# Start-up of the first layer and hand-over from the mixer's output projection to the feed-forward phase, rescheduled across ACT, Pool, PE and DVE

A Trainium2 kernel in raw Bass, reviewed for correctness before it was run.

## The reference

~~~python
import math
import jax, jax.numpy as jnp
from jax import lax
import numpy as np
D_MODEL = 1024
BATCH = 1
SEQ = 1024
DEPTH = 2
CHUNK = 64
D_MIX = D_MODEL
M_HEADS = 4
M_HEAD_DIM = 128
M_WIDTH = M_HEADS * M_HEAD_DIM
CONV_K = 4
A_HEADS = 8
A_KV_HEADS = 2
A_HEAD_DIM = 64
A_WIDTH = A_HEADS * A_HEAD_DIM
A_KV_WIDTH = A_KV_HEADS * A_HEAD_DIM
WINDOW = 128
WIN_CHUNKS = WINDOW // CHUNK
ROPE_THETA = 10000.0
D_FF = 4 * D_MODEL
EPS = 1e-6
SPLIT_SIZES = (M_WIDTH, M_WIDTH, M_WIDTH, M_HEADS, M_HEADS, M_WIDTH, A_WIDTH, A_KV_WIDTH, A_KV_WIDTH)
P_IN = sum(SPLIT_SIZES)
kernel_name = 'hymba_mlstm_swa_block'
def _rmsnorm(x, g):
    xf = x.astype(jnp.float32)
    y = xf * lax.rsqrt(jnp.mean(xf * xf, axis=-1, keepdims=True) + EPS)
    return (y * g.astype(jnp.float32)).astype(x.dtype)
def _rope(x, pos):
    half = x.shape[-1] // 2
    inv = jnp.power(ROPE_THETA, -jnp.arange(half, dtype=jnp.float32) / half)
    ang = pos.astype(jnp.float32)[:, None] * inv[None, :]
    cos = jnp.cos(ang)[None, :, None, :]
    sin = jnp.sin(ang)[None, :, None, :]
    xf = x.astype(jnp.float32)
    x1, x2 = xf[..., :half], xf[..., half:]
    return jnp.concatenate([x1 * cos - x2 * sin, x2 * cos + x1 * sin], axis=-1).astype(x.dtype)
def _causal_dwconv(u, w, b):
    C = u.shape[-1]
    y = lax.conv_general_dilated(u, w[:, None, :], window_strides=(1,), padding=[(CONV_K - 1, 0)],
                                 dimension_numbers=('NWC', 'WIO', 'NWC'), feature_group_count=C)
    return y + b
def _mlstm_chunkwise(q, k, v, i_pre, f_pre):
    B, S, H, d = q.shape
    L = CHUNK
    NC = S // L
    f32 = jnp.float32
    def to_chunks(t):
        return t.astype(f32).reshape(B, NC, L, H, -1).transpose(0, 3, 1, 2, 4)
    qc = to_chunks(q)
    kc = to_chunks(k) * (1.0 / math.sqrt(d))
    vc = to_chunks(v)
    log_f = jax.nn.log_sigmoid(to_chunks(f_pre[..., None])[..., 0])
    log_i = to_chunks(i_pre[..., None])[..., 0]
    b = jnp.cumsum(log_f, axis=-1)
    g = b[..., -1]
    a = g[..., None] - b + log_i
    m_loc = jnp.max(a, axis=-1)
    w = jnp.exp(a - m_loc[..., None])
    kw = kc * w[..., None]
    kv = jnp.einsum('bhcsk,bhcsv->bhckv', kw, vc)
    ksum = jnp.sum(kw, axis=3)
    def step(carry, inp):
        C, n, m = carry
        g_c, m_c, kv_c, ks_c = inp
        m_new = jnp.maximum(g_c + m, m_c)
        s_old = jnp.exp(g_c + m - m_new)
        s_new = jnp.exp(m_c - m_new)
        C_new = s_old[..., None, None] * C + s_new[..., None, None] * kv_c
        n_new = s_old[..., None] * n + s_new[..., None] * ks_c
        return (C_new, n_new, m_new), (C, n, m)
    init = (jnp.zeros((B, H, d, d), f32), jnp.zeros((B, H, d), f32), jnp.zeros((B, H), f32))
    xs = (jnp.moveaxis(g, 2, 0), jnp.moveaxis(m_loc, 2, 0), jnp.moveaxis(kv, 2, 0), jnp.moveaxis(ksum, 2, 0))
    _, (C_prev, n_prev, m_prev) = lax.scan(step, init, xs)
    C_prev = jnp.moveaxis(C_prev, 0, 2)
    n_prev = jnp.moveaxis(n_prev, 0, 2)
    m_prev = jnp.moveaxis(m_prev, 0, 2)
    causal = jnp.tril(jnp.ones((L, L), dtype=bool))
    Dm = b[..., :, None] - b[..., None, :] + log_i[..., None, :]
    Dm = jnp.where(causal, Dm, -jnp.inf)
    inter = b + m_prev[..., None]
    m_t = jnp.maximum(inter, jnp.max(Dm, axis=-1))
    Wd = jnp.exp(Dm - m_t[..., None]) * jnp.einsum('bhctd,bhcsd->bhcts', qc, kc)
    s_inter = jnp.exp(inter - m_t)
    num = s_inter[..., None] * jnp.einsum('bhctk,bhckv->bhctv', qc, C_prev) + jnp.einsum('bhcts,bhcsv->bhctv', Wd, vc)
    den = s_inter * jnp.einsum('bhctk,bhck->bhct', qc, n_prev) + jnp.sum(Wd, axis=-1)
    h = num / jnp.maximum(jnp.abs(den), jnp.exp(-m_t))[..., None]
    return h.transpose(0, 2, 3, 1, 4).reshape(B, S, H, d).astype(q.dtype)
def _swa_sinks(q, k, v, sinks):
    B, S, Hq, dh = q.shape
    Hkv = k.shape[2]
    G = Hq // Hkv
    L = CHUNK
    NC = S // L
    pad = WIN_CHUNKS - 1
    qb = q.reshape(B, NC, L, Hkv, G, dh)
    kb = jnp.pad(k.reshape(B, NC, L, Hkv, dh), ((0, 0), (pad, 0), (0, 0), (0, 0), (0, 0)))
    vb = jnp.pad(v.reshape(B, NC, L, Hkv, dh), ((0, 0), (pad, 0), (0, 0), (0, 0), (0, 0)))
    k_band = jnp.concatenate([kb[:, j:j + NC] for j in range(WIN_CHUNKS)], axis=2)
    v_band = jnp.concatenate([vb[:, j:j + NC] for j in range(WIN_CHUNKS)], axis=2)
    key_chunk = jnp.arange(NC)[:, None] - pad + jnp.arange(WIN_CHUNKS)[None, :]
    valid = jnp.repeat(key_chunk >= 0, L, axis=1)
    s = jnp.einsum('bcqhgd,bckhd->bhgcqk', qb, k_band).astype(jnp.float32) * (A_HEAD_DIM ** -0.5)
    s = jnp.where(valid[None, None, None, :, None, :], s, -jnp.inf)
    sink = sinks.astype(jnp.float32).reshape(Hkv, G)[None, :, :, None, None, None]
    m = jnp.maximum(jnp.max(s, axis=-1, keepdims=True), sink)
    p = jnp.exp(s - m)
    p = p / (jnp.sum(p, axis=-1, keepdims=True) + jnp.exp(sink - m))
    out = jnp.einsum('bhgcqk,bckhd->bcqhgd', p, v_band.astype(jnp.float32))
    return out.reshape(B, S, Hq * dh).astype(q.dtype)
def setup_inputs(seed: int = 0) -> dict:
    key = jax.random.key(seed)
    ks = jax.random.split(key, 16)
    f32 = jnp.float32
    x = jax.random.normal(ks[0], (BATCH, SEQ, D_MODEL), f32)
    norm1_g = 1.0 + 0.02 * jax.random.normal(ks[1], (DEPTH, D_MODEL), f32)
    w_in = jax.random.normal(ks[2], (DEPTH, D_MODEL, P_IN), f32) * D_MODEL ** -0.5
    conv_w = jax.random.normal(ks[3], (DEPTH, CONV_K, 2 * M_WIDTH), f32) * CONV_K ** -0.5
    conv_b = 0.02 * jax.random.normal(ks[4], (DEPTH, 2 * M_WIDTH), f32)
    i_bias = 0.1 * jax.random.normal(ks[5], (DEPTH, M_HEADS), f32)
    f_bias = jnp.broadcast_to(jnp.linspace(3.0, 6.0, M_HEADS, dtype=f32), (DEPTH, M_HEADS)) + 0.1 * jax.random.normal(ks[6], (DEPTH, M_HEADS), f32)
    gate_b = jnp.concatenate([i_bias, f_bias], axis=-1)
    mlstm_norm_g = 1.0 + 0.02 * jax.random.normal(ks[7], (DEPTH, M_WIDTH), f32)
    q_norm_g = 1.0 + 0.02 * jax.random.normal(ks[8], (DEPTH, A_HEAD_DIM), f32)
    k_norm_g = 1.0 + 0.02 * jax.random.normal(ks[9], (DEPTH, A_HEAD_DIM), f32)
    sinks = 0.5 * jax.random.normal(ks[10], (DEPTH, A_HEADS), f32)
    w_out = jax.random.normal(ks[11], (DEPTH, D_MIX, D_MODEL), f32) * D_MIX ** -0.5
    norm2_g = 1.0 + 0.02 * jax.random.normal(ks[12], (DEPTH, D_MODEL), f32)
    w_ff1 = jax.random.normal(ks[13], (DEPTH, D_MODEL, D_FF), f32) * D_MODEL ** -0.5
    w_ff2 = jax.random.normal(ks[14], (DEPTH, D_FF, D_MODEL), f32) * D_FF ** -0.5
    return {'x': x, 'norm1_g': norm1_g, 'w_in': w_in, 'conv_w': conv_w, 'conv_b': conv_b,
            'gate_b': gate_b, 'mlstm_norm_g': mlstm_norm_g, 'q_norm_g': q_norm_g, 'k_norm_g': k_norm_g,
            'sinks': sinks, 'w_out': w_out, 'norm2_g': norm2_g, 'w_ff1': w_ff1, 'w_ff2': w_ff2}
def reference(x, norm1_g, w_in, conv_w, conv_b, gate_b, mlstm_norm_g, q_norm_g, k_norm_g, sinks, w_out, norm2_g, w_ff1, w_ff2):
    B, S, _ = x.shape
    pos = jnp.arange(S)
    split_idx = np.cumsum(np.array(SPLIT_SIZES))[:-1].tolist()
    for l in range(DEPTH):
        h = _rmsnorm(x, norm1_g[l])
        z = h @ w_in[l]
        mq, mk, mv, mi, mf, mo, aq, ak, av = jnp.split(z, split_idx, axis=-1)
        qk = jax.nn.silu(_causal_dwconv(jnp.concatenate([mq, mk], axis=-1), conv_w[l], conv_b[l]))
        mq, mk = qk[..., :M_WIDTH], qk[..., M_WIDTH:]
        i_pre = mi + gate_b[l, :M_HEADS]
        f_pre = mf + gate_b[l, M_HEADS:]
        hm = _mlstm_chunkwise(mq.reshape(B, S, M_HEADS, M_HEAD_DIM), mk.reshape(B, S, M_HEADS, M_HEAD_DIM),
                              mv.reshape(B, S, M_HEADS, M_HEAD_DIM), i_pre, f_pre)
        hm = _rmsnorm(hm, mlstm_norm_g[l].reshape(M_HEADS, M_HEAD_DIM)) * jax.nn.sigmoid(mo).reshape(B, S, M_HEADS, M_HEAD_DIM)
        hm = hm.reshape(B, S, M_WIDTH)
        aq = _rope(_rmsnorm(aq.reshape(B, S, A_HEADS, A_HEAD_DIM), q_norm_g[l]), pos)
        ak = _rope(_rmsnorm(ak.reshape(B, S, A_KV_HEADS, A_HEAD_DIM), k_norm_g[l]), pos)
        ha = _swa_sinks(aq, ak, av.reshape(B, S, A_KV_HEADS, A_HEAD_DIM), sinks[l])
        x = x + jnp.concatenate([hm, ha], axis=-1) @ w_out[l]
        h2 = _rmsnorm(x, norm2_g[l])
        x = x + jnp.square(jax.nn.relu(h2 @ w_ff1[l])) @ w_ff2[l]
    return x
_drawn_inputs = setup_inputs
def setup_inputs(seed=0):
    import zlib
    import numpy as np
    out = dict(_drawn_inputs(seed))
    spreads = {}
    factors = {'norm1_g': 3.334,
     'conv_b': 6.906,
     'mlstm_norm_g': 5.852,
     'q_norm_g': 8.0,
     'k_norm_g': 8.0,
     'sinks': 8.0}
    for name, (base, spread) in spreads.items():
        noise = np.random.default_rng([zlib.crc32(name.encode()), seed]).standard_normal(out[name].shape)
        drawn = base * np.exp(spread * noise) if base else spread * noise
        out[name] = __import__('jax').numpy.asarray(drawn.astype(out[name].dtype))
    for name, factor in factors.items():
        out[name] = (out[name] * factor).astype(out[name].dtype)
    return out
~~~

## The kernel before

This version passed the check below.

Parts that the change does not touch are left out, as marked.

~~~python
import math
from contextlib import ExitStack
import concourse.bass as bass
from concourse import mybir
F32 = mybir.dt.float32
F32R = mybir.dt.float32r
BF16 = mybir.dt.bfloat16
ALU = mybir.AluOpType
ACT = mybir.ActivationFunctionType
AX = mybir.AxisListType
P = 128
D = 1024
S = 1024
DEPTH = 2
NT = S // P
KT = D // P
MH = 4
AH, KVH, DH = 8, 2, 64
TAPS = 4
FF = 4 * D
CH = FF // 256
EPS = 1e-6
UA, UB, UC, UF = 10, 12, 8, 4 * CH
U = UA + UB + UC
HALVES = 2 * CH
GW = 258
ZG, ZA, ZV = 0, 8, 776
ZW = 5 * GW
GC, G0 = (264, 512, 512), (0, 264, 776)
ROWP = 64 + 64 + 8 + 8
PCOL = 8 * TAPS + 8 + 4
RING = 4
def trunk_kernel(nc, x, wtoken, wstream, rows, norm_g, cols, rope, consts, selector, out):
    LN_KAPPA = math.log(4.0 * math.sqrt(P))
    es = ExitStack()
    with es:
        def sem(name):
            return es.enter_context(nc.semaphore(name))
# ... lines 39 to 176 left out
        KB = 1024
# ... lines 178 to 199 left out
        ps = es.enter_context(nc.psum_tensor("ps", [P, 8, 512], F32))
        G, SB, TB, OB = 0, 2, 4, 6
        zD = nc.dram_tensor("zD", [NT, P, ZW], F32, kind="Internal").ap()
        rowD = nc.dram_tensor("rowD", [NT, 2, MH, P], F32, kind="Internal").ap()
        gD = nc.dram_tensor("gD", [MH, P, S], F32, kind="Internal").ap()
        aD = nc.dram_tensor("aD", [NT, P, 512], F32, kind="Internal").ap()
        uD = nc.dram_tensor("uD", [CH, 2, P, 7, 2, 256], F32, kind="Internal").ap()
# ... lines 207 to 229 left out
        b_p, b_es, b_pt, b_pa, b_pd, b_pv, b_den, b_rd, b_ctx, b_ct, b_at = [
            sem(f"b_{n}") for n in ("p", "es", "pt", "pa", "pd", "pv", "den", "rd", "ctx", "ct", "at")]
        b_ao = [sem(f"b_ao{b}") for b in range(2)]
        b_go = [sem(f"b_go{b}") for b in range(2)]
        b_g, b_ev, b_tap, b_cv, b_th, b_si, b_gs, b_pad = [
            sem(f"b_{n}") for n in ("g", "ev", "tap", "cv", "th", "si", "gs", "pad")]
        c_in = [sem(f"c_in{b}") for b in range(2)]
        c_xt = [sem(f"c_xt{b}") for b in range(2)]
        c_one, c_wl = sem("c_one"), sem("c_wl")
        r_st, c_msk, t_cp = sem("r_st"), sem("c_msk"), sem("t_cp")
        c_rin = [sem(f"c_rin{b}") for b in range(2)]
        c_st, c_kt, c_ks, c_p, c_wd, c_kw, c_scl = [sem(f"c_{n}") for n in ("st", "kt", "ks", "p", "wd", "kw", "scl")]
        c_num, c_kv, c_up, c_den, c_sq, c_rs, c_hn = [
            sem(f"c_{n}") for n in ("num", "kv", "up", "den", "sq", "rs", "hn")]
        c_ht, c_mix, c_mh, c_ml, c_op, c_x, c_ah, c_al = [sem(f"c_{n}") for n in ("ht", "mix", "mh", "ml", "op", "x", "ah", "al")]
        m1_raw = [sem(f"m1_raw{c}") for c in range(2)]
        m1_sum, m1_hi, m1_lo = [sem(f"m1_{n}") for n in ("sum", "hi", "lo")]
        m2_raw, m2_sum, m2_hi, m2_lo = [sem(f"m2_{n}") for n in ("raw", "sum", "hi", "lo")]
        t_sum, t_hi, t_lo = [sem(f"t_{n}") for n in ("sum", "hi", "lo")]
# ... lines 249 to 252 left out
        STD = 2
        ORD1, ORDZ = (1, 6, 5, 2, 7, 3, 4), (1, 2, 6, 5, 4, 7, 3)
        POS1, POSZ = {r: i for i, r in enumerate(ORD1)}, {r: i for i, r in enumerate(ORDZ)}
        X = 8
        SLOT = {2: 0, 1: 1, 6: 2, 5: 3, 4: 4, 7: 5, 3: 6, X: 7}
        PLAIN = ((1, 2, 7, 4), (6, 5, 3, X))
        FM, FW = 4 * STD + 7 * (CH - STD), 5 * (CH - STD) + 2
# ... lines 260 to 262 left out
        PARTS = ((4, 7), (0, 4))
        GR, YM = CH // 2, 7 * CH
# ... lines 265 to 268 left out
        LAST = CH // 2 - 1
        ROW = (4, 5, 6, 7, 0, 1, 2, 3)
        HEAD = (0, 1, 4, 5, 2, 3, 6, 7)
# ... lines 272 to 283 left out
        def out_split(eng, l, k):
            if k in (4, 6):
                eng.wait_ge(w_lo, l * U + (UA + UB + RING + {4: 1, 6: 2}[k]))
            else:
                eng.wait_ge(c_wl, l * 6 + {0: 1, 1: 2, 2: 3, 3: 4, 5: 5, 7: 6}[k])
# ... lines 289 to 292 left out
        def _(sp):
            sp.dma_start(ident[:], consts[0]).then_inc(s_const, 16)
            def unit_a(l, n, slot):
                sp.wait_ge(w_lo, l * U + max(n + 1, RING))
                sp.dma_start(raw[slot][:], wtoken[l, n]).then_inc(s_raw[slot], 16)
            def unit(l, n, slot):
                sp.wait_ge(w_lo, l * U + (n + 1))
                k = n - (UA + UB)
                at = n - UA if k < 0 else UB + ROW[k]
                sp.dma_start(raw[slot][:, 0:D], wstream[l, at]).then_inc(s_raw[slot], 16)
            for l in range(DEPTH):
                def load_par(l):
                    sp.dma_start(rowp[:], rows[l].partition_broadcast(P)).then_inc(s_par, 16)
                    sp.dma_start(pcol[:], cols[l]).then_inc(s_par, 16)
                    sp.dma_start(sel[:], selector).then_inc(s_par, 16)
                if l == 0:
                    sp.dma_start(gB[:], norm_g[l, 0].partition_broadcast(P)).then_inc(s_gain, 16)
                    for n in range(4):
                        unit_a(l, n, n)
                    for t in range(3, NT):
                        sp.dma_start(xs[:, t, :], x_t[t]).then_inc(s_x[t], 16)
                    load_par(l)
                    sp.dma_start(maskf[:], consts[2]).then_inc(s_mask, 16)
                    sp.dma_start(tri[:], consts[1]).then_inc(s_mask, 16)
                for n in range(RING, UA):
                    unit_a(l, n, n % RING)
                def load_qk(i, a):
                    sp.dma_start(zq[a][:], zD[i, :, ZA:ZA + 640]).then_inc(b_zq[a], 16)
                    sp.dma_start(ropeT[a][:], rope[i]).then_inc(b_zq[a], 16)
# ... lines 322 to 330 left out
                alone(sp)
                sp.dma_start(rowD[:, 0].rearrange("t h c -> h t c"), Mneg[:].rearrange("h (t c) -> h t c", c=P)).then_inc(r_st, 16)
                sp.wait_ge(a_eR, l + 1)
                alone(sp)
                sp.dma_start(rowD[:, 1].rearrange("t h c -> h t c"), eRow[:].rearrange("h (t c) -> h t c", c=P)).then_inc(r_st, 16)
                def load_v(i, a, first):
                    sp.dma_start(v1[a][:, :, 0:DH], zD[i, :, ZA + 640:ZV].rearrange("p (g d) -> p g d", d=DH)).then_inc(b_v[a], 16)
# ... lines 338 to 341 left out
                def load_b(j, last):
                    if not last:
                        for a in range(2):
                            T = l * NT + j * 2 + a
# ... lines 346 to 350 left out
                        for k in range(3):
                            s = (2 + k) % RING
                            sp.wait_ge(w_lo, l * U + (j * 3 + k) + (UA + RING + 1))
                            sp.dma_start(raw[s][:, 0:D], wstream[l, j * 3 + (k + 3)]).then_inc(s_raw[s], 16)
                        for a in range(2):
# ... lines 356 to 380 left out
                def load_rows(i, p):
                    sp.dma_start(rwB[p][:], rowD[i].partition_broadcast(P)).then_inc(c_rin[p], 16)
                sp.wait_ge(r_st, (l + 1) * 32)
                alone(sp)
                load_rows(0, 0); load_rows(1, 1)
# ... lines 386 to 411 left out
                def load_x(i, p, store):
                    sp.wait_ge(c_x, l * (2 * NT) + (i * 2 - 2))
                    alone(sp)
                    sp.dma_start(xt[1 - p][:], res_t[i - 1]).then_inc(c_xt[1 - p], 16)
# ... lines 416 to 435 left out
                sp.dma_start(gB[:], norm_g[l, 1].partition_broadcast(P)).then_inc(s_gain, 16)
                sp.wait_ge(w_lo, l * U + (UA + UB + RING + 2))
                alone(sp)
                sp.wait_ge(c_wl, l * 6 + 6)
# ... lines 440 to 579 left out
        BLOCK = ((0, 0, 0, 258), (1, 0, 6, 252), (1, 252, 0, 258), (2, 0, 2, 256), (2, 256, 0, 256))
        MORE = {1: (0, 258, 0, 6), 3: (1, 510, 0, 2)}
        def unit_raw(n, more=False):
            _, _, c, w = MORE[n // 2] if more else BLOCK[n // 2]
            return raw[n % RING][:].rearrange("p (k c) -> p k c", c=GW)[:, :, c:c + w]
        def unit_in(n, tensors, more=False):
            g, c, _, w = MORE[n // 2] if more else BLOCK[n // 2]
            return tensors[g][:, n % 2 * 4:n % 2 * 4 + 4, c:c + w]
# ... lines 588 to 591 left out
        def _(act):
            def split_a(l, n):
# ... lines 594 to 596 left out
                landed(act, l, n % RING, n // RING, 0)
                nc.scalar.copy(unit_in(n, ahi), unit_raw(n)).then_inc(w_hi, 1)
            def more_hi(l):
                for m in (2, 3):
# ... lines 601 to 603 left out
            def split_hi(l, slot, before, use, dst):
                landed(act, l, slot, before, use)
                nc.scalar.copy(dst, raw[slot][:, 0:D]).then_inc(w_hi, 1)
            def square(nb, n):
                t = tile_of(nb, n)
                if nb > 0 and nb % 2 == 0:
                    act.wait_ge(y_acc, y_done(nb // 2 - 1, t % 4 // 2))
                else:
                    act.wait_ge(s_x[t], 16)
                act.wait_ge(n_ss, nb * NT + (n + 1))
                nc.scalar.activation(junk[:], xs[:, t, :], ACT.Square, accum_out=ssA[:, n:n + 1]).then_inc(n_ss, 1)
            def norm_hi(nb, n):
                t = tile_of(nb, n)
                act.wait_ge(n_tr, nb * NT + (n + 1 + 2))
                bank = norm_bank(nb, n)
                nc.scalar.copy(hT[:, t // 4, 0, :, (t % 4) * P:(t % 4) * P + P],
                               ps[:, bank:bank + 2, :].rearrange("p b (k c) -> p (b k) c", c=P)).then_inc(n_hi, 1)
            for t in range(3):
                act.dma_start(xs[:, t, :], x_t[t]).then_inc(s_x[t], 16)
            act.sem_inc(s_spill, 16 * NT)
            for l in range(DEPTH):
                def evacuate(g, t):
                    b = t % 4
                    q = g * 2 + t // 4
                    act.wait_ge(a_done, l * (3 * NT) + g * NT + (t + 1))
                    act.wait_ge(a_out[b], (l * 96 + q * 16) + 1)
                    if q > 0 and g < 2:
# ... lines 631 to 635 left out
                    act.wait_ge(b_zq[a], n * 32 + 32)
                    if a == 0:
                        act.wait_ge(b_rq, T + 1)
                    else:
                        act.wait_ge(b_ss, T)
                    nc.scalar.activation(rc[:], zq[a][:], ACT.Square).then_inc(b_sq, 1)
                if l == 0:
                    square(l * 2, 0); square(l * 2, 1)
                    split_a(l, 0)
                    square(l * 2, 2)
                    split_a(l, 1)
                    more_hi(l)
                for t in range(NT):
                    if l == 0 or t >= 2:
                        norm_hi(l * 2, t)
                    if t + 3 < NT and (l == 0 or t >= 1):
                        square(l * 2, t + 3)
                    if 2 <= t < 6:
                        if t == 2 and l > 0:
                            act.wait_ge(y_m, l * YM)
                        split_a(l, t)
                    if t >= 1:
                        evacuate(0, t - 1)
# ... lines 659 to 682 left out
                def step_b(j, last):
                    T = [l * NT + j * 2, l * NT + (j * 2 + 1)]
                    H = l * 24 + j * 6
                    V = l * 16 + j * 4
# ... lines 687 to 757 left out
                def decays(j, p, first):
                    i = j * 2 + p
                    T = l * NT + i
                    act.wait_ge(c_msk, T + 1)
                    if not first:
                        act.wait_ge(c_kw, T)
# ... lines 764 to 767 left out
                def att_hi(j, p):
                    T = l * NT + j * 2 + p
                    act.wait_ge(c_in[p], (l * 4 + j) * 32 + 32)
                    act.wait_ge(c_op, T * 2 + 2)
                    nc.scalar.copy(mxh[p][:, 0:4, :], att[p][:]).then_inc(c_ah, 1)
                step_b(0, False)
# ... lines 774 to 776 left out
                def split_out(k):
                    if k in (4, 5):
                        act.wait_ge(s_par, l * 80 + 80)
                    else:
                        s = (1 + k if k < 4 else k - 5) % RING
                        landed(act, l, s, slotA[s] + slotB[s], k // 6)
                    nc.scalar.copy(woh[ROW[k]], out_raw(k)).then_inc(w_hi, 1)
                def squares(j, p):
                    T = l * NT + j * 2 + p
# ... lines 786 to 790 left out
                def mix_hi(j, p):
                    T = l * NT + j * 2 + p
                    act.wait_ge(c_mix, T + 1)
                    nc.scalar.copy(mxh[p][:, 4:8, :], mixf[:]).then_inc(c_mh, 1)
                def square_x(j, p):
                    i = j * 2 + p
                    act.wait_ge(c_x, l * (2 * NT) + (i * 2 + 2))
                    act.wait_ge(n_ss, (l * 2 + 1) * NT + i)
                    nc.scalar.activation(junk[:], xs[:, i - 1, :], ACT.Square, accum_out=ssA[:, bass.ds(i - 1, 1)]).then_inc(n_ss, 1)
# ... lines 800 to 811 left out
                with act.Fori(1, NT // 2 - 1) as j:
                    chunk(j, 0, j); chunk(j, 1, j + 1)
                J = NT // 2 - 1
                chunk(J, 0, J)
                squares(J, 1); mix_hi(J, 1); square_x(J, 1)
                def plain_hi(i, q):
                    act.wait_ge(m1_raw[i], l * (16 * CH) + 32)
                    nc.scalar.copy(w1s[:, SLOT[PLAIN[i][q]], 0, :], w1_plain(i, q)).then_inc(m1_hi, 1)
                act.wait_ge(c_kv, (l + 1) * NT)
                plain_hi(0, 0); plain_hi(0, 1)
                act.wait_ge(n_tr, (l * 2 + 1) * NT + (2 + 2))
                norm_hi(l * 2 + 1, 0); norm_hi(l * 2 + 1, 1)
                nb = l * 2 + 1
                def w1_hi(j, c, pos):
                    r = ORD1[pos]
                    if isinstance(j, int) and j == 1 and c == 0:
                        act.wait_ge(f_m, l * FM + {1: 4, 6: 7, 5: 7, 2: 4, 7: 4, 3: 8, 4: 4}[r])
                    else:
                        act.wait_ge(f_m, made(l, j, c - 1, r))
                    if r in (1, 2, 4):
# ... lines 832 to 867 left out
                    if t == 3:
                        nc.scalar.copy(b_at_h[12], hTf[:, 1, 1, 0:4, :]).then_inc(t_hi, 1)
                    else:
                        nc.scalar.copy(t_at[t][:, 0], tf[t][:, 1]).then_inc(t_hi, 1)
                def plainly(t):
                    bank = norm_bank(nb, t)
                    act.wait_ge(n_tr, nb * NT + (t + 1 + 2))
                    nc.scalar.copy(tf[1][:, 0, :, t * P:(t + 1) * P], ps[:, bank, :].rearrange("p (k c) -> p k c", c=P))
                    return nc.scalar.copy(b21[:, :, t * P:(t + 1) * P], ps[:, bank + 1, :].rearrange("p (k c) -> p k c", c=P))
                act.wait_ge(n_lo, nb * NT + (2 + 2))
                for t in range(2):
                    plainly(t).then_inc(t_cp, 1)
                plain_hi(0, 2); plain_hi(0, 3)
                square(nb, NT - 1)
                for t in range(2, NT):
                    if t < 4:
                        plainly(t)
                    norm_hi(nb, t)
                    if t >= 4:
                        plain_hi(1, t - 4)
                for n, (a, hf) in enumerate(((0, 0), (1, 0))):
                    plain_hidden(0, n, a, hf)
                sum_hi(0, 1); sum_hi(1, 2)
                for n, (a, hf) in enumerate(((0, 1), (1, 1))):
                    plain_hidden(0, n + 2, a, hf)
                sum_hi(2, 4)
                u_his(0, 0)
# ... lines 895 to 931 left out
                FZ = l * FM + FM - 7
                AZ = l * FW + FW - 7
# ... lines 934 to 965 left out
        def _(pool):
# ... lines 967 to 969 left out
            def lo(l, n, slot, hi_ap, lo_ap):
                pool.wait_ge(w_hi, l * U + n + 1)
                nc.gpsimd.tensor_tensor(lo_ap, raw[slot][:, 0:D], hi_ap.bitcast(F32), ALU.subtract).then_inc(w_lo, 1)
            def scale(nb, t):
                pool.wait_ge(n_ss, nb * NT + (t + 2))
                alone(pool)
                nc.gpsimd.tensor_scalar(ssA[:, t:t + 1], ssA[:, t:t + 1], 1.0 / D, EPS, ALU.mult, ALU.add).then_inc(n_v, 1)
                pool.wait_ge(n_v, nb * NT + (t + 1))
                nc.gpsimd.tensor_tensor(rsA[:, t:t + 1], ssA[:, t:t + 1], half[:, 0:1], ALU.pow).then_inc(n_rs, 1)
            def more_lo(l):
                pool.wait_ge(w_more, 2 * l + 1)
                for m in (2, 3):
                    e = nc.gpsimd.tensor_tensor(unit_in(m, alo, True), unit_raw(m, True), unit_in(m, ahi, True).bitcast(F32), ALU.subtract)
                e.then_inc(w_more, 1)
            def scales_and_units(nb, unit, more):
                scale(nb, 0); scale(nb, 1)
                unit(0); unit(1)
                more(0)
                for t in (2, 3, 4):
                    scale(nb, t)
                unit(2)
                scale(nb, 5)
                unit(3)
                for t in (6, 7):
                    scale(nb, t)
            for l in range(DEPTH):
                def tables(a, T, n):
                    pool.wait_ge(b_zq[a], n * 32 + 32)
                    pool.wait_ge(b_rc, T + 1)
                    for m in range(2):
# ... lines 1000 to 1022 left out
                def unit_a(n):
                    pool.wait_ge(w_hi, l * U + (n + 1))
                    for m in ahead(n):
                        nc.gpsimd.tensor_tensor(unit_in(m, alo, True), unit_raw(m, True), unit_in(m, ahi, True).bitcast(F32), ALU.subtract)
                    nc.gpsimd.tensor_tensor(unit_in(n, alo), unit_raw(n), unit_in(n, ahi).bitcast(F32), ALU.subtract).then_inc(w_lo, 1)
                if l == 0:
                    scales_and_units(l * 2, unit_a, more_lo)
# ... lines 1030 to 1059 left out
                def masked(j, p):
                    pool.wait_ge(c_rin[p], (l * 4 + j) * 16 + 16)
                    nc.gpsimd.tensor_tensor(mgB[p], mgB[p], maskf[:].unsqueeze(1).to_broadcast([P, MH, P]), ALU.add).then_inc(c_msk, 1)
                def att_lo(j, p):
                    T = l * NT + (j * 2 + p)
                    pool.wait_ge(c_ah, T + 1)
                    nc.gpsimd.tensor_tensor(mxl[p][:, 0:4, :], att[p][:], mxh[p][:, 0:4, :].bitcast(F32), ALU.subtract).then_inc(c_al, 1)
                pool.wait_ge(s_mask, 32)
                masked(0, 0); masked(0, 1)
                att_lo(0, 0)
                def lo_out(k):
                    pool.wait_ge(w_hi, l * U + (UA + UB + k + 1))
                    nc.gpsimd.tensor_tensor(wol[ROW[k]], out_raw(k), woh[ROW[k]].bitcast(F32), ALU.subtract).then_inc(w_lo, 1)
                def scale_c(j, p):
                    T = l * NT + (j * 2 + p)
# ... lines 1075 to 1079 left out
                def mix_lo(j, p):
                    pool.wait_ge(c_mh, l * NT + (j * 2 + p) + 1)
                    nc.gpsimd.tensor_tensor(mxl[p][:, 4:8, :], mixf[:], mxh[p][:, 4:8, :].bitcast(F32), ALU.subtract).then_inc(c_ml, 1)
                scale_c(0, 0)
                lo_out(4)
# ... lines 1085 to 1093 left out
                J = NT // 2 - 1
                chunk(J, 0, J)
                nb = l * 2 + 1
                E = NT - 2
# ... lines 1098 to 1104 left out
                def plain_lo(i, q):
                    pool.wait_ge(m1_hi, l * FM + (4 * i + q + 1))
                    s = SLOT[PLAIN[i][q]]
                    nc.gpsimd.tensor_tensor(w1s[:, s, 1, :], w1_plain(i, q), w1s[:, s, 0, :].bitcast(F32), ALU.subtract).then_inc(m1_lo, 1)
                plain_lo(0, 0); plain_lo(0, 1)
                for _ in range(6):
                    pool.sem_inc(w_lo, 1)
                def w1_lo(j, c, pos):
                    r = ORD1[pos]
                    s = SLOT[r]
                    pool.wait_ge(m1_hi, made(l, j, c, r))
                    nc.gpsimd.tensor_tensor(w1s[:, s, 1, :], w1_from(r), w1s[:, s, 0, :].bitcast(F32), ALU.subtract).then_inc(m1_lo, 1)
                def w2_lo(g, r):
                    pool.wait_ge(m2_hi, l * (7 * GR) + (g * 7 + (POS2[r] + 1)))
                    nc.gpsimd.tensor_tensor(w2s[r][:, 1], w2_from(r), w2s[r][:, 0].bitcast(F32), ALU.subtract).then_inc(m2_lo, 1)
                for q in range(2, 4):
                    plain_lo(0, q)
# ... lines 1122 to 1146 left out
        def _(pe):
# ... lines 1148 to 1172 left out
            for l in range(DEPTH):
# ... lines 1174 to 1203 left out
                def rows_t():
                    pe.wait_ge(a_aN, l + 1)
                    pe.wait_ge(n_lo, l * (2 * NT) + (NT + 2))
                    for t in range(NT):
                        pe.transpose(ps[0:MH, SB + t // 4, (t % 4) * P:(t % 4) * P + P], bN[:, t * MH:(t + 1) * MH], ident[:])
# ... lines 1209 to 1224 left out
                def step_b(j, first, last):
                    T = [l * NT + j * 2, l * NT + (j * 2 + 1)]
                    H = l * 24 + j * 6
                    def big(x):
                        k3 = x // 2
                        s = (2 + k3) % RING
                        if x % 2 == 0:
                            pe.wait_ge(w_lo, l * U + j * 3 + (UA + k3 + 1 + RING))
                        if first and x < 2:
                            pe.wait_ge(a_ev, (l + 1) * (3 * NT) + (x + 1))
# ... lines 1235 to 1319 left out
                step_b(MH - 1, False, True)
                def row(p, n, k):
                    w, m = slice(n * 512, (n + 1) * 512), (k + 4) % KT
                    for a, b in ((mxh, woh), (mxh, wol), (mxl, woh)):
                        mm = pe.matmul(ps[:, G + n, :], a[p][:, m, :], b[k][:, w],
                                       start=(k == 4 and a is mxh and b is woh), stop=(k == 3 and a is mxl), skip_group_check=True)
                    return mm
                def project(T, p, n, att_part, mix_part):
                    if att_part:
                        pe.wait_ge(c_al, T + 1)
                        pe.wait_ge(c_x, T * 2 + (n + 1))
                        for k in range(4, KT):
                            row(p, n, k)
                    if mix_part:
                        pe.wait_ge(c_mh, T + 1)
                        pe.wait_ge(c_ml, T + 1)
                        for k in range(4):
                            mm = row(p, n, k)
                        mm.then_inc(c_op, 1)
                def step_c(j, p, first):
                    i = j * 2 + p
                    T = l * NT + i
                    second = isinstance(j, int) and i == 1
                    if not first:
                        if not second:
                            scores_c(j, p, i, T)
                            project(T - 1, 1 - p, 0, True, False)
                        pe.wait_ge(c_mix, T)
                        keys_t()
# ... lines 1349 to 1369 left out
                    if first:
                        scores_c(0, 1, 1, T + 1)
                        pe.wait_ge(c_al, T + 1)
                        pe.wait_ge(c_x, T * 2 + 2)
                        for k in range(4):
                            out_split(pe, l, k)
                            for n in range(2):
                                row(p, n, ROW[k])
                    elif second:
                        pe.wait_ge(c_mh, T)
                        pe.wait_ge(c_ml, T)
                        for k in range(4, 8):
                            out_split(pe, l, k)
                            for n in range(2):
                                mm = row(1 - p, n, ROW[k])
                                if k == 7:
                                    mm.then_inc(c_op, 1)
                    else:
                        project(T - 1, 1 - p, 1, True, True)
# ... lines 1389 to 1391 left out
                        mm = pe.transpose(ps[:, TB + 1, h * P:(h + 1) * P], hn[:, h, :], ident[:])
                    mm.then_inc(c_ht, 1)
                step_c(0, 0, True); step_c(0, 1, False)
                step_c(1, 0, False); step_c(1, 1, False)
                with pe.Fori(2, NT // 2) as j:
                    step_c(j, 0, False)
                    step_c(j, 1, False)
                project(l * NT + (NT - 1), 1, 0, True, True)
                norm_t(l * 2 + 1, 0)
                project(l * NT + (NT - 1), 1, 1, True, False)
                norm_t(l * 2 + 1, 1)
                project(l * NT + (NT - 1), 1, 1, False, True)
                norm_t(l * 2 + 1, 2)
                nb = l * 2 + 1
                def plain(out_ap, i, a, th, c0, n):
                    pairs = []
                    for k in range(KT):
                        s, c = SLOT[PLAIN[i][2 * a + k // 4]], (k % 4) * P
                        pairs.append((w1s[:, s, 0, c:c + P], w1s[:, s, 1, c:c + P], hT[:, th, 0, k, c0:c0 + n], hT[:, th, 1, k, c0:c0 + n]))
                    return three(out_ap, pairs)
                for q in range(4):
                    pe.wait_ge(n_lo, nb * NT + (2 * q + 2 + 2))
                    for a in range(2):
                        if q == 0:
# ... lines 1416 to 1422 left out
                        if 2 * q + a + 3 in (3, 4):
                            pe.wait_ge(t_cp, l * 2 + (2 * q + a + 1))
                        if 2 * q + a + 3 < NT:
                            norm_t(nb, 2 * q + a + 3)
# ... lines 1427 to 1505 left out
        def _(dve):
            V = nc.vector
# ... lines 1508 to 1520 left out
            def scale(nb, n):
                dve.wait_ge(n_rs, nb * NT + (n + 1))
                dve.wait_ge(n_tr, nb * NT + (n + 1))
                if n == 0:
                    dve.wait_ge(s_gain, nb * 16 + 16)
                V.scalar_tensor_tensor(ybuf[n % 2][:], xs[:, tile_of(nb, n), :], rsA[:, n:n + 1], gB[:], ALU.mult, ALU.mult).then_inc(n_y, 1)
            def norm_lo(nb, n):
                t = tile_of(nb, n)
                bank = norm_bank(nb, n)
                dve.wait_ge(n_hi, nb * NT + (n + 1))
                V.tensor_tensor(hT[:, t // 4, 1, :, (t % 4) * P:(t % 4) * P + P], ps[:, bank:bank + 2, :].rearrange("p b (k c) -> p (b k) c", c=P),
                                hT[:, t // 4, 0, :, (t % 4) * P:(t % 4) * P + P].bitcast(F32), ALU.subtract).then_inc(n_lo, 1)
            for l in range(DEPTH):
                def ssq(a, T):
# ... lines 1535 to 1554 left out
                                    rsb[a][:, 0:AH].rearrange("p (g m) -> p g m", g=2).unsqueeze(3).to_broadcast([P, 2, 4, DH]), ALU.mult)
                    V.tensor_tensor(rq[:, 4], rc[:, 512:640].rearrange("p (g d) -> p g d", d=DH),
                                    rsb[a][:, AH:AH + 2].unsqueeze(2).to_broadcast([P, 2, DH]), ALU.mult).then_inc(b_rq, 1)
                def gates(t):
                    dve.wait_ge(a_ev, l * (3 * NT) + (t + 1 + 2))
                    V.tensor_tensor(gN[:, tile_of(l * 2, t), :], zst[t % 4][:, ZG:ZG + 8], rowp[:, 136:144], ALU.add).then_inc(a_gN, 1)
                if l == 0:
                    scale(l * 2, 0)
                    scale(l * 2, 1)
                for t in range(NT):
                    if l == 0 or t >= 2:
                        norm_lo(l * 2, t)
                        if t + 2 < NT:
                            scale(l * 2, t + 2)
                    if t == (1 if l == 0 else 3):
                        dve.wait_ge(s_par, l * 80 + 48)
                        V.tensor_scalar(rowp[:, 0:DH], rowp[:, 0:DH], DH ** -0.5, None, ALU.mult).then_inc(s_mult, 1)
                        V.tensor_scalar(nsink[:], rowp[:, 128:136], -1.0, None, ALU.mult)
                    if t >= (2 if l == 0 else 4):
                        gates(t - 2 if l == 0 else t - 4)
                for t in range(NT - 2 if l == 0 else NT - 4, NT):
                    gates(t)
                dve.wait_ge(a_gN, (l + 1) * NT)
                dve.wait_ge(a_ln, l * 3 + 3)
                V.scalar_tensor_tensor(logf[:].rearrange("p (t h) -> p t h", h=MH), gN[:, :, 4:8], 0.0,
                                       gln[:].rearrange("p (t h) -> p t h", h=MH), ALU.min, ALU.subtract).then_inc(a_logf, 1)
                V.memset(eRow[:], 0.0).then_inc(a_rz, 1)
                V.memset(Minit[:], 0.0).then_inc(a_rz, 1)
# ... lines 1583 to 1585 left out
                V.tensor_tensor(aN[:].rearrange("p (t h) -> p t h", h=MH), gN[:, :, 0:4],
                                bN[:].rearrange("p (t h) -> p t h", h=MH), ALU.subtract).then_inc(a_aN, 1)
                dve.wait_ge(a_row, l + 1)
                dve.wait_ge(a_rz, (l + 1) * 2)
# ... lines 1590 to 1597 left out
                V.tensor_tensor(eRow[:].rearrange("h (t c) -> h t c", c=P), Minit[:].unsqueeze(2).to_broadcast([MH, NT, P]),
                                Mneg[:].rearrange("h (t c) -> h t c", c=P), ALU.subtract).then_inc(a_max, 1)
                dve.wait_ge(a_max, l * 4 + 4)
                V.tensor_scalar(Mneg[:], Mneg[:], -1.0, None, ALU.mult).then_inc(a_neg, 1)
                dve.wait_ge(a_mn, l + 1)
                V.scalar_tensor_tensor(emN[:], ps[:, OB + 1, 64:64 + NT * MH], LN_KAPPA, bN[:], ALU.add, ALU.subtract).then_inc(a_em, 1)
                ssq(0, l * NT); ssq(1, l * NT + 1)
                rotate(0, l * NT, True)
# ... lines 1606 to 1625 left out
                def step_b(j, first, last):
                    T = [l * NT + j * 2, l * NT + (j * 2 + 1)]
                    H = l * 24 + j * 6
                    W = l * 16 + j * 4
# ... lines 1630 to 1719 left out
                def lo_out(k):
                    dve.wait_ge(w_hi, l * U + (UA + UB + k + 1))
                    V.tensor_tensor(wol[ROW[k]], out_raw(k), woh[ROW[k]].bitcast(F32), ALU.subtract).then_inc(c_wl, 1)
                def step_c(j, p, first, last):
                    i = j * 2 + p
                    T = l * NT + i
# ... lines 1726 to 1785 left out
                def residual(l, j, p, n, back):
                    i1 = (j * 2 + p) - back
                    dve.wait_ge(c_op, l * (2 * NT) + (i1 * 2 + (n + 5)))
                    q = (p + back) % 2
                    if q == 0:
# ... lines 1791 to 1793 left out
                    c = slice(n * 512, (n + 1) * 512)
                    V.tensor_tensor(xs[:, i1, c], ps[:, G + n, :], xt[q][:, c], ALU.add).then_inc(c_x, 1)
                step_c(0, 0, True, False)
                step_c(0, 1, False, False)
                step_c(1, 0, False, False)
                step_c(1, 1, False, False)
                with dve.Fori(2, NT // 2 - 1) as j:
                    step_c(j, 0, False, False)
                    step_c(j, 1, False, False)
                step_c(NT // 2 - 1, 0, False, False)
                step_c(NT // 2 - 1, 1, False, True)
                residual(l, NT // 2, 0, 0, 1)
                nb = l * 2 + 1
                scale(nb, 2)
                norm_lo(nb, 0)
                residual(l, NT // 2, 0, 1, 1)
                norm_lo(nb, 1)
                scale(nb, 3)
                for t in range(2, NT):
                    if t == 4:
                        dve.wait_ge(s_spill, l * (32 * NT) + 32 * NT)
                    if t >= 4:
                        bank, c = norm_bank(nb, t), (t - 4) * P
                        norm_lo(nb, t)
                        V.tensor_tensor(tf[1][:, 1, :, c:c + P], ps[:, bank, :].rearrange("p (k c) -> p k c", c=P), tf[1][:, 0, :, c:c + P], ALU.subtract).then_inc(t_sum, 1)
                        if t + 2 < NT:
                            scale(nb, t + 2)
                        dve.wait_ge(t_sum, l * 11 + (2 * t - 7))
                        V.tensor_tensor(tf[2][:, 1, :, c:c + P], ps[:, bank + 1, :].rearrange("p (k c) -> p k c", c=P), tf[1][:, 1, :, c:c + P], ALU.subtract).then_inc(t_sum, 1)
                    else:
                        norm_lo(nb, t)
                        scale(nb, t + 2)
                SUB = ALU.subtract
# ... lines 1827 to 1840 left out
                def u_los(j, c, part):
# ... lines 1842 to 1845 left out
                    u = uf[c % 2][:, i0:i1, :]
                    V.tensor_tensor(u.bitcast(F32R), u, uh[:, i0:i1, :].bitcast(F32), ALU.subtract).then_inc(u_lo, 1)
                def w1_sums(j, c):
                    n = l * (4 * (CH - STD)) + (j * 8 + 4 * (c - STD))
# ... lines 1850 to 1852 left out
                    dve.wait_ge(m1_sum, n + 1)
                    V.tensor_tensor(sS[:, 1, :], sS[:, 0, :], a11, ALU.subtract).then_inc(m1_sum, 1)
                    V.tensor_tensor(a21, a11, a21, ALU.subtract).then_inc(m1_sum, 1)
                    dve.wait_ge(m1_sum, n + 2)
                    V.tensor_tensor(sS[:, 2, :], a12, sS[:, 1, :], ALU.subtract).then_inc(m1_sum, 1)
                def t_lo_of(n, t):
                    dve.wait_ge(t_hi, l * 4 + (n + 1))
# ... lines 1860 to 1915 left out
                def w2_sum(g, n):
# ... lines 1917 to 1921 left out
                    out_, a, b = ((tS[0][:], b12, b11), (tS[1][:], b22, tS[0][:]), (b12, b22, b12), (tS[2][:], b21_, tS[1][:]))[n]
                    V.tensor_tensor(out_, a, b, ALU.subtract).then_inc(m2_sum, 1)
                def add(g, b, r, first):
                    dve.wait_ge(y_m, l * YM + (g * 14 + (7 * b + POS2[r] + 1)))
# ... lines 1926 to 1940 left out
                FZ = l * FM + FM - 7
                AZ = l * FW + FW - 7
# ... lines 1943 to 2011 left out
def kernel(**inputs):
# ... lines 2013 to 2017 left out
    L = DEPTH
# ... lines 2019 to 2049 left out
    for name, v in (("x", a["x"]), ("wtoken", wtoken), ("wstream", wstream), ("rows", rows), ("norm_g", norm_g),
                    ("cols", cols), ("rope", rope), ("consts", consts), ("selector", selector)):
        arrays[f"in_{name}"] = np.ascontiguousarray(v)
        args.append(nc.dram_tensor(f"in_{name}", arrays[f"in_{name}"].shape, F32, kind="ExternalInput").ap())
    args.append(nc.dram_tensor("out_y", (1, S, D), F32, kind="ExternalOutput").ap())
# ... lines 2055 to 2058 left out
~~~

## The change

The change shortens two serial stretches. At the start of layer 0, DVE takes over the low-part subtractions of the first two weight units from Pool, ACT copies the first normalised tile out of PSUM earlier, and one x tile moves from the ACT queue to the SP queue. At the end of the mixer, all four plain weight copies run before the second norm, and a new semaphore `c_ap` lets `norm_hi` start once the attention half of the last projection is done. `norm_lo(nb, 1)` moves ahead of the last residual, and each `norm_hi` precedes its `plainly` copy. Direct waits on `c_op` and `c_x` replace what the old `n_lo` wait implied.

~~~diff
--- before.py
+++ after.py
@@ -235,9 +235,9 @@
             sem(f"b_{n}") for n in ("g", "ev", "tap", "cv", "th", "si", "gs", "pad")]
         c_in = [sem(f"c_in{b}") for b in range(2)]
         c_xt = [sem(f"c_xt{b}") for b in range(2)]
         c_one, c_wl = sem("c_one"), sem("c_wl")
-        r_st, c_msk, t_cp = sem("r_st"), sem("c_msk"), sem("t_cp")
+        r_st, c_msk, t_cp, c_ap = sem("r_st"), sem("c_msk"), sem("t_cp"), sem("c_ap")
         c_rin = [sem(f"c_rin{b}") for b in range(2)]
         c_st, c_kt, c_ks, c_p, c_wd, c_kw, c_scl = [sem(f"c_{n}") for n in ("st", "kt", "ks", "p", "wd", "kw", "scl")]
         c_num, c_kv, c_up, c_den, c_sq, c_rs, c_hn = [
             sem(f"c_{n}") for n in ("num", "kv", "up", "den", "sq", "rs", "hn")]
@@ -308,9 +308,9 @@
                 if l == 0:
                     sp.dma_start(gB[:], norm_g[l, 0].partition_broadcast(P)).then_inc(s_gain, 16)
                     for n in range(4):
                         unit_a(l, n, n)
-                    for t in range(3, NT):
+                    for t in range(2, NT):
                         sp.dma_start(xs[:, t, :], x_t[t]).then_inc(s_x[t], 16)
                     load_par(l)
                     sp.dma_start(maskf[:], consts[2]).then_inc(s_mask, 16)
                     sp.dma_start(tri[:], consts[1]).then_inc(s_mask, 16)
@@ -617,9 +617,9 @@
                 act.wait_ge(n_tr, nb * NT + (n + 1 + 2))
                 bank = norm_bank(nb, n)
                 nc.scalar.copy(hT[:, t // 4, 0, :, (t % 4) * P:(t % 4) * P + P],
                                ps[:, bank:bank + 2, :].rearrange("p b (k c) -> p (b k) c", c=P)).then_inc(n_hi, 1)
-            for t in range(3):
+            for t in range(2):
                 act.dma_start(xs[:, t, :], x_t[t]).then_inc(s_x[t], 16)
             act.sem_inc(s_spill, 16 * NT)
             for l in range(DEPTH):
                 def evacuate(g, t):
@@ -641,13 +641,14 @@
                     nc.scalar.activation(rc[:], zq[a][:], ACT.Square).then_inc(b_sq, 1)
                 if l == 0:
                     square(l * 2, 0); square(l * 2, 1)
                     split_a(l, 0)
-                    square(l * 2, 2)
+                    norm_hi(l * 2, 0)
                     split_a(l, 1)
                     more_hi(l)
+                    square(l * 2, 2)
                 for t in range(NT):
-                    if l == 0 or t >= 2:
+                    if t >= (1 if l == 0 else 2):
                         norm_hi(l * 2, t)
                     if t + 3 < NT and (l == 0 or t >= 1):
                         square(l * 2, t + 3)
                     if 2 <= t < 6:
@@ -817,10 +818,11 @@
                 def plain_hi(i, q):
                     act.wait_ge(m1_raw[i], l * (16 * CH) + 32)
                     nc.scalar.copy(w1s[:, SLOT[PLAIN[i][q]], 0, :], w1_plain(i, q)).then_inc(m1_hi, 1)
                 act.wait_ge(c_kv, (l + 1) * NT)
-                plain_hi(0, 0); plain_hi(0, 1)
-                act.wait_ge(n_tr, (l * 2 + 1) * NT + (2 + 2))
+                for q in range(4):
+                    plain_hi(0, q)
+                act.wait_ge(c_ap, l + 1)
                 norm_hi(l * 2 + 1, 0); norm_hi(l * 2 + 1, 1)
                 nb = l * 2 + 1
                 def w1_hi(j, c, pos):
                     r = ORD1[pos]
@@ -873,17 +875,18 @@
                     bank = norm_bank(nb, t)
                     act.wait_ge(n_tr, nb * NT + (t + 1 + 2))
                     nc.scalar.copy(tf[1][:, 0, :, t * P:(t + 1) * P], ps[:, bank, :].rearrange("p (k c) -> p k c", c=P))
                     return nc.scalar.copy(b21[:, :, t * P:(t + 1) * P], ps[:, bank + 1, :].rearrange("p (k c) -> p k c", c=P))
-                act.wait_ge(n_lo, nb * NT + (2 + 2))
+                act.wait_ge(c_op, l * (2 * NT) + (2 * NT + 4))
                 for t in range(2):
                     plainly(t).then_inc(t_cp, 1)
-                plain_hi(0, 2); plain_hi(0, 3)
-                square(nb, NT - 1)
                 for t in range(2, NT):
+                    norm_hi(nb, t)
                     if t < 4:
                         plainly(t)
-                    norm_hi(nb, t)
+                    if t == 2:
+                        act.wait_ge(c_x, l * (2 * NT) + (2 * NT + 2))
+                        square(nb, NT - 1)
                     if t >= 4:
                         plain_hi(1, t - 4)
                 for n, (a, hf) in enumerate(((0, 0), (1, 0))):
                     plain_hidden(0, n, a, hf)
@@ -982,12 +985,12 @@
                     e = nc.gpsimd.tensor_tensor(unit_in(m, alo, True), unit_raw(m, True), unit_in(m, ahi, True).bitcast(F32), ALU.subtract)
                 e.then_inc(w_more, 1)
             def scales_and_units(nb, unit, more):
                 scale(nb, 0); scale(nb, 1)
-                unit(0); unit(1)
                 more(0)
                 for t in (2, 3, 4):
                     scale(nb, t)
+                pool.wait_ge(w_lo, RING + 2)
                 unit(2)
                 scale(nb, 5)
                 unit(3)
                 for t in (6, 7):
@@ -1328,15 +1331,16 @@
                     if att_part:
                         pe.wait_ge(c_al, T + 1)
                         pe.wait_ge(c_x, T * 2 + (n + 1))
                         for k in range(4, KT):
-                            row(p, n, k)
+                            mm = row(p, n, k)
                     if mix_part:
                         pe.wait_ge(c_mh, T + 1)
                         pe.wait_ge(c_ml, T + 1)
                         for k in range(4):
                             mm = row(p, n, k)
                         mm.then_inc(c_op, 1)
+                    return mm
                 def step_c(j, p, first):
                     i = j * 2 + p
                     T = l * NT + i
                     second = isinstance(j, int) and i == 1
@@ -1397,9 +1401,9 @@
                     step_c(j, 0, False)
                     step_c(j, 1, False)
                 project(l * NT + (NT - 1), 1, 0, True, True)
                 norm_t(l * 2 + 1, 0)
-                project(l * NT + (NT - 1), 1, 1, True, False)
+                project(l * NT + (NT - 1), 1, 1, True, False).then_inc(c_ap, 1)
                 norm_t(l * 2 + 1, 1)
                 project(l * NT + (NT - 1), 1, 1, False, True)
                 norm_t(l * 2 + 1, 2)
                 nb = l * 2 + 1
@@ -1560,11 +1564,17 @@
                     V.tensor_tensor(gN[:, tile_of(l * 2, t), :], zst[t % 4][:, ZG:ZG + 8], rowp[:, 136:144], ALU.add).then_inc(a_gN, 1)
                 if l == 0:
                     scale(l * 2, 0)
                     scale(l * 2, 1)
+                    dve.wait_ge(w_hi, 1)
+                    V.tensor_tensor(unit_in(0, alo), unit_raw(0), unit_in(0, ahi).bitcast(F32), ALU.subtract).then_inc(w_lo, 1)
                 for t in range(NT):
                     if l == 0 or t >= 2:
                         norm_lo(l * 2, t)
+                        if l == 0 and t == 0:
+                            dve.wait_ge(w_hi, 2)
+                            dve.wait_ge(w_lo, RING + 1)
+                            V.tensor_tensor(unit_in(1, alo), unit_raw(1), unit_in(1, ahi).bitcast(F32), ALU.subtract).then_inc(w_lo, 1)
                         if t + 2 < NT:
                             scale(l * 2, t + 2)
                     if t == (1 if l == 0 else 3):
                         dve.wait_ge(s_par, l * 80 + 48)
@@ -1805,10 +1815,10 @@
                 residual(l, NT // 2, 0, 0, 1)
                 nb = l * 2 + 1
                 scale(nb, 2)
                 norm_lo(nb, 0)
+                norm_lo(nb, 1)
                 residual(l, NT // 2, 0, 1, 1)
-                norm_lo(nb, 1)
                 scale(nb, 3)
                 for t in range(2, NT):
                     if t == 4:
                         dve.wait_ge(s_spill, l * (32 * NT) + 32 * NT)
~~~

## The check

The check is the build for the chip, then a run in the instruction-level simulator with its race detector on. The run must end, and the outputs must be finite and agree with the reference within bounds. The ways it can end:

A. it passes
B. a data race: two accesses to the same memory (SBUF, PSUM or DRAM) that nothing orders, a PSUM bank conflict among them
C. a semaphore race: a wait that different increments can meet, or an increment or clear that is not ordered with a wait and can change what the wait sees
D. deadlock or hang: instructions wait on each other for ever, whether the build finds the cycle, the simulator stops, or the run times out
E. NaN or inf turns up in an output or on the way
F. wrong values: finite, but they differ from the reference by more than the check allows
G. a read of memory that was never written or still holds another tile's data, or an access out of bounds
H. the build refuses the kernel: no space, an operand or instruction that the hardware rules do not allow, or a check of the builder such as low-precision accumulation
I. the chip stops the program with an error

## The review, before the run

**Start-up counts.** `unit_a` on SP waits for at least RING, so `w_lo` must begin at 4.
- DVE's unit 0 makes it 5 and unit 1 makes it 6. Unit 1 waits `w_hi >= 2` and `w_lo >= RING + 1`.
- Pool's unit 2 waits `w_lo >= RING + 2`, so its increment cannot stand in for DVE's.
- SP's reload of slot 0 needs 5 and of slot 1 needs 6, each reached only after the reader of that slot.

The interleaved `more` columns (258:264) are disjoint from 0:258. The earlier version already had ACT writing such columns while Pool read their neighbours.

**Start-up deadlock.**
- ACT's early `norm_hi(0, 0)` needs `n_tr` at 3. That needs DVE `scale(0)`, Pool `scale(0)` and `square(0)`, all earlier in their streams.
- DVE's unit 1 needs `split_a(1)`, which follows `norm_hi(0)`.
- Pool's `scale(2)` needs `square(2)`, now after `more_hi`. Pool's `more(0)` needs only `more_hi`.

No cycle was found. `s_x[2]` is still raised once.

**Semaphores at the hand-over.** `c_ap` rises once per layer, on the last attention matmul, against a wait of `l + 1`. `project` returns a bound `mm` on every path. `square(nb, NT - 1)` now has its own `c_x` wait, which the old `n_lo` wait gave indirectly.

**G banks.** `norm_lo(nb, 1)` now precedes the last residual, so PE's `n_lo` wait at q = 0 no longer covers DVE's read of `ps[:, G + 1, :]`. `norm_t(nb, 3)` needs `scale(nb, 3)`, which follows that residual on DVE. Plain output that goes to G for a = 0 and to G + 1 for a = 1 is therefore ordered. The output bank is not shown.

**PE reuse of norm banks.** The `t_cp` waits suggest that `norm_t(3)` and `norm_t(4)` overwrite what `plainly(0)` and `plainly(1)` read.
- `norm_t(5)` is ordered after `plainly(2)`. `scale(5)` follows `norm_lo(3)`, which waits for `norm_hi(3)`, which follows `plainly(2)` on ACT.
- `norm_t(6)` is ordered after `plainly(3)` through `norm_hi(4)`, `norm_lo(4)` and `scale(6)`.

These two pairs are ordered; the norm banks are not shown.

**ACT against DVE on the norm banks: least trust.** `norm_lo(nb, t)` on DVE reads `ps[:, bank:bank + 2, :]`. `plainly(t)` on ACT reads `bank` and `bank + 1` of the same tile.
- Before, `plainly(0)` and `plainly(1)` waited `n_lo >= nb*NT + 4`, so both DVE reads had ended. For t = 2 and 3, `plainly` came before `norm_hi`, whose `n_hi` releases DVE.
- Now `norm_hi(nb, 2)` raises `n_hi`, DVE starts `norm_lo(nb, 2)`, and ACT goes straight into `plainly(2)` on the same two banks. The same holds for t = 3.
- For t = 0 and 1, the `c_op` wait says PE has finished the last projection. It says nothing about DVE's `norm_lo`.

No semaphore separates these reads. The Trainium skill's PSUM page says ScalarE and VectorE reading one bank and quadrant at once is a collision, reads against reads included. The bytes are never wrong by data dependence, so this turns on whether the detector counts two reads of a bank. The old order kept them apart in every visible place.

**Overlaid SBUF.** `plain_hi(0, 2)` and `plain_hi(0, 3)` write `w1s` slots 5 and 4. They used to follow the `n_lo` wait, hence the last projection and residual; now they follow only `c_kv`. If those slots share bytes with `mxh`, `mxl`, `mixf` or `xt`, that is a race as well. The layout is not shown.

**Numerics and build.** The moved subtraction is the same fp32 operation, in a form DVE already uses in `lo_out`. Operands start in the same partition quadrant. No new unwritten read was found: DVE's `tf[1]` reads at t = 4 to 7 follow `n_hi` of tile 4, after every `plainly`.

Chances: A 40, B 48, C 3, D 3, E 1, F 2, G 1, H 1, I 1.

Forecast: B.

## The result

The version failed with a data race.

~~~text
RaceCondition: Single-core race (core 0)
WRITE(w1s_175) without proper synchronization with prior op READ(mxh1_165) which is PE instruction #2168, but this WRITE is only synchronized with PE instructions through #2157.
Prior Instruction I-8366 :  PE Matmult out=[dt.float32@ps_set:[[4096, 128], [1, 512]]] in=[dt.float32r@wo_57_set+7168:[[16384, 128], [1, 512]], dt.float32r@mxh1_165_set+384:[[1024, 128], [1, 128]]] start_tensor_calc=False stop_tensor_calc=False tile_size=(128, 128) tile_position=(0, 0) 
Current Instruction I-2775 : ACT TensorCopy wait:S[m1_raw0]>=32 out=[dt.float32r@w1s_175_set+5120:[[8192, 128], [1, 512]]] in=[dt.float32@rawf_172_set+1024:[[2048, 128], [1, 512]]]  update:S[m1_hi]++1
~~~

## The repair

A later version passed the same check. Against the failing version:

~~~diff
--- before.py
+++ after.py
@@ -813,20 +813,19 @@
                 with act.Fori(1, NT // 2 - 1) as j:
                     chunk(j, 0, j); chunk(j, 1, j + 1)
                 J = NT // 2 - 1
                 chunk(J, 0, J)
                 squares(J, 1); mix_hi(J, 1); square_x(J, 1)
                 def plain_hi(i, q):
                     act.wait_ge(m1_raw[i], l * (16 * CH) + 32)
                     nc.scalar.copy(w1s[:, SLOT[PLAIN[i][q]], 0, :], w1_plain(i, q)).then_inc(m1_hi, 1)
                 act.wait_ge(c_kv, (l + 1) * NT)
-                for q in range(4):
-                    plain_hi(0, q)
+                plain_hi(0, 0); plain_hi(0, 1)
                 act.wait_ge(c_ap, l + 1)
                 norm_hi(l * 2 + 1, 0); norm_hi(l * 2 + 1, 1)
                 nb = l * 2 + 1
                 def w1_hi(j, c, pos):
                     r = ORD1[pos]
                     if isinstance(j, int) and j == 1 and c == 0:
                         act.wait_ge(f_m, l * FM + {1: 4, 6: 7, 5: 7, 2: 4, 7: 4, 3: 8, 4: 4}[r])
                     else:
                         act.wait_ge(f_m, made(l, j, c - 1, r))
@@ -871,26 +870,28 @@
                         nc.scalar.copy(b_at_h[12], hTf[:, 1, 1, 0:4, :]).then_inc(t_hi, 1)
                     else:
                         nc.scalar.copy(t_at[t][:, 0], tf[t][:, 1]).then_inc(t_hi, 1)
                 def plainly(t):
                     bank = norm_bank(nb, t)
                     act.wait_ge(n_tr, nb * NT + (t + 1 + 2))
                     nc.scalar.copy(tf[1][:, 0, :, t * P:(t + 1) * P], ps[:, bank, :].rearrange("p (k c) -> p k c", c=P))
                     return nc.scalar.copy(b21[:, :, t * P:(t + 1) * P], ps[:, bank + 1, :].rearrange("p (k c) -> p k c", c=P))
                 act.wait_ge(c_op, l * (2 * NT) + (2 * NT + 4))
+                plain_hi(0, 2); plain_hi(0, 3)
+                act.wait_ge(n_lo, nb * NT + (2 + 2))
+                act.wait_ge(c_x, l * (2 * NT) + (2 * NT + 2))
                 for t in range(2):
                     plainly(t).then_inc(t_cp, 1)
                 for t in range(2, NT):
-                    norm_hi(nb, t)
                     if t < 4:
                         plainly(t)
-                    if t == 2:
-                        act.wait_ge(c_x, l * (2 * NT) + (2 * NT + 2))
+                    norm_hi(nb, t)
+                    if t == 3:
                         square(nb, NT - 1)
                     if t >= 4:
                         plain_hi(1, t - 4)
                 for n, (a, hf) in enumerate(((0, 0), (1, 0))):
                     plain_hidden(0, n, a, hf)
                 sum_hi(0, 1); sum_hi(1, 2)
                 for n, (a, hf) in enumerate(((0, 1), (1, 1))):
                     plain_hidden(0, n + 2, a, hf)
                 sum_hi(2, 4)
~~~

## Which parts matter

Each of these was run through the same check:

- only the part of the repair at lines 822 to 823 (from `for q in range(4):`) of the failing version: failed with a data race ("PsumBankConflict: PSUM bank conflict (core 0): Activation READ(ps) and the earlier DVE READ(ps) both use PSUM bank 4, partitions 0-31, and nothing orders them: the earlier instruction is DVE instruction #420 and engine Activation is only synchronized with DVE instructions through #417. Two engines may not access one 2048-byte PSUM bank within the same 32-partition quadrant at the same time, reads included and whether or not their bytes overlap (here partitions 0-127 on DVE and 0-127 on Activation): the bank is one single-ported RAM per partition and the ")
- only the part of the repair at lines 880 to 880 (from `for t in range(2):`) of the failing version: failed with a data race, as before
- only the part of the repair at lines 883 to 887 (from `norm_hi(nb, t)`) of the failing version: failed with a data race, as before
- the repair without its part at lines 822 to 823 (from `for q in range(4):`) of the failing version: failed with a data race, as before
- the repair without its part at lines 880 to 880 (from `for t in range(2):`) of the failing version: failed with a data race ("PsumBankConflict: PSUM bank conflict (core 0): Activation READ(ps) and the earlier DVE READ(ps) both use PSUM bank 4, partitions 0-31, and nothing orders them: the earlier instruction is DVE instruction #420 and engine Activation is only synchronized with DVE instructions through #417. Two engines may not access one 2048-byte PSUM bank within the same 32-partition quadrant at the same time, reads included and whether or not their bytes overlap (here partitions 0-127 on DVE and 0-127 on Activation): the bank is one single-ported RAM per partition and the ")
- the repair without its part at lines 883 to 887 (from `norm_hi(nb, t)`) of the failing version: failed with a data race ("PsumBankConflict: PSUM bank conflict (core 0): DVE READ(ps) and the earlier Activation READ(ps) both use PSUM bank 2, partitions 0-31, and nothing orders them: the earlier instruction is Activation instruction #372 and engine DVE is only synchronized with Activation instructions through #371. Two engines may not access one 2048-byte PSUM bank within the same 32-partition quadrant at the same time, reads included and whether or not their bytes overlap (here partitions 0-127 on Activation and 0-127 on DVE): the bank is one single-ported RAM per partition a")

## Why

**The first failure: `w1s` written while PE still reads `mxh`.** The new loop `for q in range(4): plain_hi(0, q)` stands directly after `act.wait_ge(c_kv, (l + 1) * NT)` and before `act.wait_ge(c_ap, l + 1)`.

The write in the message has a row of 8192 elements, which is 8 slots × 2 halves × 512. Offset 5120 is 5 × 1024, so it is slot 5, high half. `PLAIN[0]` is (1, 2, 7, 4) and `SLOT[7]` is 5, so this is `plain_hi(0, 2)`. Its source offset 1024 is 2 × 512, which agrees. The threshold 32 is `l * (16 * CH) + 32` for l = 0.

The read starts at `mxh1` + 384, which is 3 × 128, so m = 3. From `(k + 4) % KT` that gives k = 7, in the attention half. The output is bank 0, which is `G` with n = 0. Within `step_c`, `mxh[1]` is projected when p = 0. The copy waits for the layer's full `c_kv` count. If `c_kv` rises once per chunk, that count is reached only in the p = 1 step of chunk 7. The remaining read of `mxh[1]` with n = 0 is then the call after the loop, `project(l * NT + (NT - 1), 1, 0, True, True)`.

So the order of events is as follows. PE raises the last `c_kv` and goes on to that projection. ACT gets past its `c_kv` wait, copies slots 0 and 1, and writes slot 5. The message shows that slot 5 shares SBUF bytes with `mxh1`. ACT is ordered with PE only through #2157, and the read is #2168.

The earlier version ran copies 0 and 1 at this place. It held copies 2 and 3 until after the `n_lo` wait, which follows the last residual on DVE and so the last projection on PE.

**What removes it.** The hunk at 822 to 823 takes copies 2 and 3 out of the early place. The hunk at 880 puts them after `act.wait_ge(c_op, l * (2 * NT) + (2 * NT + 4))`. The last residual waits for 7 × 2 + 1 + 5 = 20, and 2 × 8 + 4 = 20, so this is the increment of the final projection's last matmul. No projection of the layer then still reads `mxh`, so this is a cure. Without the hunk at 822 to 823 the same race returns.

**Two more faults behind it, both PSUM bank conflicts.**
- Without the hunk at 880, ACT and DVE both read bank 4 unordered. The `c_op` wait speaks for PE and says nothing of DVE's `norm_lo` of tiles 0 and 1, which reads the banks that `plainly` reads. The restored `n_lo` wait orders them. In that run `plain_hi(0, 2)` and `plain_hi(0, 3)` are absent altogether, and the conflict comes first.
- Without the hunk at 883 to 887, bank 2 conflicts. `norm_hi(nb, t)` raises `n_hi` and releases `norm_lo`, while ACT's next copy in `plainly(t)` reads the same bank. DVE is ordered through ACT #371 and the conflicting read is #372. Putting `plainly(t)` before `norm_hi` makes `n_hi` cover it.

All three hunks are therefore needed.

**What is not at fault.** The start-up rearrangement, `c_ap`, the return from `project` and the early `norm_lo(nb, 1)` all stay in the version that passed.

**Not settled.**
- Whether slot 4 also overlaps live data.
- Whether placing copies 2 and 3 after `c_ap` would be enough (not run).
- Which of tiles 0 and 1 met the bank 4 conflict.
- Whether the earlier `c_x` wait and the move of `square` to t = 3 matter by themselves. They were not run alone.

## On a chip

Yes: engines run in parallel unless a semaphore orders them, so ACT can overwrite `mxh1` with w1 weights before PE has read it, and the projection would then be wrong; this rests on the code and the tool's report of shared bytes. The two conflicts behind it could also do harm when the reads overlap in time: the Trainium skill's PSUM page says such collisions, reads against reads included, end in an error status and give mostly wrong data to the readers.

## The review in hindsight

The letter was right, and the fault that fired first is named under "Overlaid SBUF": copies 2 and 3 "used to follow the n_lo wait" and "now they follow only `c_kv`". The review left this conditional, since it could not see whether the bytes are shared. It did not use the stronger hint in the diff: copies 0 and 1 already ran early in the passing version while 2 and 3 were held back, so the held pair deserved more suspicion.

The place it trusted least, ACT against DVE on the norm banks, was not the first message, but it is a real fault in both halves it described. The run without the hunk at 880 shows it for tile 0 or tile 1, and the run without the hunk at 883 to 887 shows it for the reordered loop.

The weak step is "this turns on whether the detector counts two reads of a bank", with 40 left on a pass. The page cited just before it already states that two reads collide. "The bytes are never wrong by data dependence" also understates the harm, because that page reports wrong data for colliding readers.

## What to carry to other kernels

When a wait is replaced by a narrower one, list every instruction behind the old wait and every engine it covered. Here `n_lo` had ordered ACT with both PE and DVE, while `c_op` orders it with PE and not with DVE's `norm_lo` of tiles 0 and 1. When a copy moves ahead of a wait, ask what else may occupy its destination, because buffers with different names can share bytes. Before a producer raises its release semaphore, finish every other read it makes of that PSUM bank, or wait for the consumer's read before reading the bank again, because two engines reading one bank and quadrant at the same time collide.
